# A change to a kernel

A Trainium2 kernel in Tile. Each change is traced through the code before it is run; then its result is given, and at the end why.

## The inputs

From the reference program:

~~~python
D_MODEL = 2048
BATCH = 1
SEQ = 256
DEPTH = 1
DEC_BATCH = 8
DEC_SEQ = 1
PAST_LEN = 2048
PAGE_SIZE = 128
H_A = 8
CH_A = D_MODEL // (2 * H_A)
W_A = H_A * CH_A
CHUNK = 128
H_B = 8
DK_B = D_MODEL // (2 * H_B)
DV_B = DK_B
W_B = H_B * DV_B
RET_CHUNK = 128
ROPE_THETA = 10000.0
IN_COLS = 2 * W_A + 4 * W_B
N_MEM = 256
H_X = 4
DH_X = D_MODEL // H_X
D_FF = 4 * D_MODEL
EPS = 1e-6
kernel_name = "hymba_gmlp_retnet_memxattn_step"
_first_inputs = setup_inputs
_narrow_inputs = setup_inputs
~~~

The reference program's inputs, by name, type and shape:

~~~text
x_prompt: float32 [1, 256, 2048]
x_sample: float32 [8, 1, 2048]
mem_prompt: float32 [1, 256, 2048]
cache_mem_k: float32 [1, 8, 256, 4, 512]
cache_mem_v: float32 [1, 8, 256, 4, 512]
state_ret: float32 [1, 8, 8, 128, 128]
norm1_g: float32 [1, 2048]
w_in: float32 [1, 2048, 6144]
sgu_norm_g: float32 [1, 1024]
sgu_w_s: float32 [1, 8, 128, 128]
sgu_b: float32 [1, 8, 128]
ret_gn_g: float32 [1, 1024]
w_out: float32 [1, 2048, 2048]
norm2_g: float32 [1, 2048]
mem_norm_g: float32 [1, 2048]
w_cq: float32 [1, 2048, 2048]
w_ck: float32 [1, 2048, 2048]
w_cv: float32 [1, 2048, 2048]
w_co: float32 [1, 2048, 2048]
norm3_g: float32 [1, 2048]
w_ff1: float32 [1, 2048, 8192]
w_ff2: float32 [1, 8192, 2048]
final_norm_g: float32 [2048]
~~~

## The kernel

This version passes the check below. Parts that the changes do not touch are left out, as marked.

~~~python
from collections import deque
import concourse.bass as bass
import concourse.tile as tile
from concourse import mybir
F32 = mybir.dt.float32
F32R = mybir.dt.float32r
AF = mybir.ActivationFunctionType
ALU = mybir.AluOpType
T = 264
NS = 8
EPS = 1e-6
NSLOT = 27
TOK = ((8, 128), (136, 128), (0, 8))
N_RAW = 6
# ... lines 15 to 20 stand in the diff
GAMMA = [1.0 - 2.0 ** (-5 - h) for h in range(8)]
def build(tc, I, O):
    nc = tc.nc
    pe, act, dve, gp, sp = nc.tensor, nc.scalar, nc.vector, nc.gpsimd, nc.sync
    cst = tc.tile_pool(name="cst", bufs=1)
    wpool = tc.tile_pool(name="wpool", bufs=1)
    spool = tc.tile_pool(name="spool", bufs=1)
    tpool = tc.tile_pool(name="tpool", bufs=1)
    psum = tc.tile_pool(name="psum", bufs=1, space=bass.MemoryType.PSUM)
    with cst as cst, wpool as wpool, spool as spool, tpool as tpool, psum as psum:
        with tc.manual_schedule():
            _emit(nc, pe, act, dve, gp, sp, cst, wpool, spool, tpool, psum, I, O)
def _emit(nc, pe, act, dve, gp, sp, cst, wpool, spool, tpool, psum, I, O):
# ... lines 34 to 49 stand in the diff
    grow = cst.tile([96, 128], F32, name="grow")
    gcol = cst.tile([128, 96], F32, name="gcol")
    ones = cst.tile([128, 256], F32, name="ones")
    neghalf = cst.tile([128, 4], F32, name="neghalf")
    kdec = cst.tile([128, 16], F32, name="kdec")
    onehot = cst.tile([128, 256], F32R, name="onehot")
    w00 = cst.tile([8, 8], F32, name="w00")
    halfgn = cst.tile([128, 8], F32, name="halfgn")
    def gain(base, k):
        return gcol[:, base + k:base + k + 1]
    def rsqrt(out, in_, n):
        p = in_.shape[0]
        gp.tensor_tensor(out=out, in0=in_, in1=neghalf[0:p, 0:n], op=ALU.pow)
# ... lines 63 to 65 left out
    def group_act(w, row0, col0, nk, opnd, evict, pre=None):
        st = {}
        def mm(ci, hi, lo):
            if ci == 0:
                st["ps"] = [bank([128, T], "acc") for _ in range(4)]
            for m in range(4):
                for k in range(2):
                    kt = 2 * ci + k
                    xh, xl = opnd(kt)
                    a = hi[:, k, m * 128:(m + 1) * 128]
                    b = lo[:, k, m * 128:(m + 1) * 128]
                    ps = st["ps"][m][:]
# ... lines 78 to 83 stand in the diff
                pre=pre[ci] if pre and ci in pre else None,
                post=(lambda: evict(st["ps"])) if ci == nk // 2 - 1 else None))
    def group_mem(w, col0, opnd, evict):
        st = {}
        def mm(ci, hi, lo):
            if ci == 0:
                st["ps"] = [bank([128, 512], "acc") for _ in range(2)]
            for tq in range(2):
                for k in range(2):
                    kt = 2 * ci + k
                    mh, ml = opnd(kt)
                    a = mh[:, tq * 128:(tq + 1) * 128]
                    b = ml[:, tq * 128:(tq + 1) * 128]
                    ps = st["ps"][tq][:]
# ... lines 98 to 103 stand in the diff
    tasks = deque()
    now = [0]
    rate = [1]
    def defer(gen, delay=1, front=False, lane=None):
        e = [now[0] + delay, gen, lane]
        if front:
            tasks.appendleft(e)
        else:
            tasks.append(e)
    def run_tasks():
        n = rate[0]
        done = []
        used = set()
        for e in list(tasks):
            if n == 0:
                break
            if e[2] is not None:
                if e[2] in used:
                    continue
                used.add(e[2])
# ... lines 124 to 136 stand in the diff
            for _ in e[1]:
                pass
    def transpose(out, in_):
        p = in_.shape[0]
        pe.transpose(out, in_, ident[0:p, 0:p])
    hT = [slot([128, 4, T], f"hT{g}") for g in range(4)]
    def split(hi, lo, src, scale=None):
        if scale is None:
            act.copy(hi, src)
            dve.tensor_tensor(out=lo, in0=src, in1=hi.bitcast(F32), op=ALU.subtract)
        else:
            act.activation(hi, src, AF.Copy, scale=scale)
            dve.scalar_tensor_tensor(out=lo, in0=src, scalar=scale, in1=hi.bitcast(F32),
                                     op0=ALU.mult, op1=ALU.subtract)
    class Stats:
# ... lines 152 to 157 stand in the diff
                self.first = False
            else:
                t = t264("sqt")
# ... lines 161 to 166 stand in the diff
            for i, (c0, n) in enumerate(TOK):
                pe.matmul(ps[0:n, i, :], lhsT=self.acc[:, c0:c0 + n], rhs=ones[:, 0:128], start=True, stop=True)
            dve.tensor_scalar(out=v[:, 0:2], in0=ps[:, 0:2, 0], scalar1=EPS, scalar2=None, op0=ALU.add)
# ... lines 170 to 175 stand in the diff
            ps = misc([128, T], "rsb")
            for i, (c0, n) in enumerate(TOK):
                d = tpool.tile([128, 128], F32, name="dg", tag="ex", bufs=3)
                dve.tensor_scalar(out=d[0:n, 0:n], in0=ident[0:n, 0:n], scalar1=r[0:n, i:i + 1], scalar2=None,
                                  op0=ALU.mult)
                pe.matmul(ps[:, c0:c0 + n], lhsT=ones[0:n, 128:256], rhs=d[0:n, 0:n], start=True, stop=True)
            o = tpool.tile([128, T], F32, name="rstd", tag="rstd", bufs=2)
            act.copy(o[:], ps[:])
            return o
    S = {}
    sp.dma_start(out=cmat[:], in_=I["c_mat"])
    xn, xs = [], []
    xsrc = I["x_prompt"].rearrange("b (t p) d -> p (b t) d", p=128)
    def load_x(s):
        x = slot([128, 2, 512], "xn")
        sp.dma_start(out=x[:], in_=xsrc[:, :, s * 512:(s + 1) * 512])
        xn.append(x)
        if s % 2 == 0:
            y = slot([8, 1024], "xs")
            sp.dma_start(out=y[:], in_=I["x_sample"][:, 0, s * 512:s * 512 + 1024])
            xs.append(y)
    load_x(0)
    for name, base, n in (("norm1_g", G_N1, 16), ("sgu_norm_g", G_SGU, 8), ("ret_gn_g", G_GN, 8),
                          ("norm2_g", G_N2, 16), ("mem_norm_g", G_MEM, 16), ("norm3_g", G_N3, 16)):
        act.dma_start(out=grow[base:base + n, :], in_=I[name].rearrange("o (r p) -> (o r) p", p=128))
# ... lines 201 to 208 left out
    zt = half("zt")
# ... lines 210 to 212 left out
    A = [(slot([128, 4, T], "xh", F32R), slot([128, 4, T], "xl", F32R)) for _ in range(4)]
    st1 = Stats()
    def opnd_of(tiles):
        return lambda kt: (tiles[kt // 4][0][:, kt % 4, :], tiles[kt // 4][1][:, kt % 4, :])
    def prep_x(s):
        for k in range(4):
            kt = 4 * s + k
            ps = misc([128, T], "xt")
            y = xs[s // 2]
            c = (s % 2) * 512 + k * 128
            transpose(ps[:, 0:8], y[:, c:c + 128])
# ... lines 224 to 230 stand in the diff
                                     op0=ALU.mult, op1=ALU.subtract)
            st1.add(h)
    def late_loads():
        rope = slot([128, 2, T], "rope")
        sp.dma_start(out=rope[:], in_=I["c_rope"].rearrange("p (a t) -> p a t", a=2))
        wsn = slot([128, 8, 128], "wsn")
        sp.dma_start(out=wsn[:], in_=I["sgu_w_s"].rearrange("o h i j -> i (o h) j"))
        bbc = slot([128, 8, 128], "bbc")
        sp.dma_start(out=bbc[:].rearrange("p h i -> p (h i)"),
                     in_=I["sgu_b"].rearrange("o h i -> (o h i)").partition_broadcast(128))
        gbc = slot([8, 1024], "gbc")
        sp.dma_start(out=gbc[:], in_=I["sgu_norm_g"].rearrange("o f -> (o f)").partition_broadcast(8))
# ... lines 243 to 279 stand in the diff
            def gen():
                for i, (c0, n) in enumerate(TOK):
                    tp = misc([n, 512], "tp")
                    for m in range(4):
                        transpose(tp[:, m * 128:(m + 1) * 128], ge[:, m, c0:c0 + n])
                    act.activation(S["vn"][i][:, g * 512:(g + 1) * 512], tp[:], AF.Copy, scale=0.5,
                                   accum_out=S["vsum"][i][0:n, g:g + 1])
                    yield
            defer(gen())
            if g == 1:
                defer(ln_gen(), 2)
# ... lines 291 to 294 left out
    def ln_gen():
        for i in range(3):
            x = S["vn"][i]
            p = x.shape[0]
            sm = S["vsum"][i]
            mu = small([128, 1], "mu")
            dve.tensor_scalar(out=mu[0:p, :], in0=sm[0:p, 0:1], scalar1=sm[0:p, 1:2], scalar2=1.0 / 1024,
                              op0=ALU.add, op1=ALU.mult)
            dve.tensor_scalar(out=x[:], in0=x[:], scalar1=mu[0:p, :], scalar2=None, op0=ALU.subtract)
            jk = slot([p, 1024], "jk")
            ss = small([128, 1], "ss")
            act.activation(jk[:], x[:], AF.Square, accum_out=ss[0:p, :])
            va = small([128, 1], "va")
            dve.tensor_scalar(out=va[0:p, :], in0=ss[0:p, :], scalar1=1.0 / 1024, scalar2=EPS,
                              op0=ALU.mult, op1=ALU.add)
            rs = small([128, 1], "rs")
            rsqrt(rs[0:p, :], va[0:p, :], 1)
            dve.tensor_scalar(out=x[:], in0=x[:], scalar1=rs[0:p, :], scalar2=None, op0=ALU.mult)
# ... lines 313 to 319 stand in the diff
        S["wst"] = wst
        for q in range(2):
            tp = misc([128, 4, 128], "tp")
            for h in range(4):
                transpose(tp[:, h, :], S["wsn"][:, q * 4 + h, :])
            dve.tensor_tensor(out=wst[:, q * 4:q * 4 + 4, :], in0=tp[:],
                              in1=trilt.unsqueeze(1).broadcast_to([128, 4, 128]), op=ALU.mult)
            yield
        dg = cst.tile([8, 8, 8], F32, name="dg")
# ... lines 329 to 333 left out
    def spatial_gen(h):
        vn = S["vn"]
        c = slice(h * 128, (h + 1) * 128)
        ps = misc([128, T], "spp")
# ... lines 338 to 341 left out
        o = S["spat"][h // 4][:, h % 4, :]
        dve.scalar_tensor_tensor(
            out=o[:, 8:T].rearrange("p (q i) -> p q i", q=2),
            in0=ps[:, 8:T].rearrange("p (q i) -> p q i", q=2), scalar=gain(G_SGU, h),
            in1=S["bbc"][:, h, :].unsqueeze(1).broadcast_to([128, 2, 128]), op0=ALU.mult, op1=ALU.add)
        dve.tensor_scalar(out=o[:, 0:8], in0=ps[:, 0:8], scalar1=gain(G_SGU, h),
                          scalar2=S["bbc"][:, h, 0:1], op0=ALU.mult, op1=ALU.add)
        yield
    mix = []
    def ev_u(g):
# ... lines 352 to 367 stand in the diff
            o = slot([128, 4, T], which)
# ... lines 369 to 383 stand in the diff
            vt = slot([128, 4, T], "vt")
            S.setdefault("v", []).append(vt)
            for m in range(4):
                dve.tensor_tensor(out=vt[:, m, :], in0=ps[m][:], in1=S["rs1"][:], op=ALU.mult)
            if g == 0:
                S["state"] = {}
                load_state(0)
            for h in range(4 * g, 4 * g + 4):
                defer(ret_gen(h))
        return ev
    def load_state(h):
        if h < 8:
            t = slot([128, 8, 128], "state")
            sp.dma_start(out=t[:], in_=I["state_ret"][0, :, h].rearrange("b d e -> d b e"))
            d = tpool.tile([128, 256], F32, name="dec", tag="ex", bufs=3)
            sp.dma_start(out=d[:], in_=I["c_dec"][:, h * 256:(h + 1) * 256])
            S["state"][h] = (t, d)
    def ret_gen(h):
        g, m = h // 4, h % 4
        qt, kt, vt = S["q"][g][:, m, :], S["k"][g][:, m, :], S["v"][g][:, m, :]
        load_state(h + 1)
        st, dec = S["state"].pop(h)
        def row(name):
            return tpool.tile([128, 384], F32, name=name, tag="st", bufs=6)
        kn, vn = row("kn"), row("vn")
        for src, dst in ((kt, kn), (vt, vn)):
            tp = misc([128, 384], "tp")
            for i, (c0, n) in enumerate(TOK):
                transpose(tp[0:n, i * 128:(i + 1) * 128], src[:, c0:c0 + n])
            if dst is kn:
                for i in range(2):
                    act.activation(kn[:, i * 128:(i + 1) * 128], tp[:, i * 128:(i + 1) * 128], AF.Copy,
                                   scale=kdec[:, i * 8 + h:i * 8 + h + 1])
            else:
                act.copy(vn[:, 0:256], tp[:, 0:256])
            act.copy(dst[0:8, 256:384], tp[0:8, 256:384])
        yield
        sc = misc([128, 384], "sc")
        pe.matmul(sc[:, 0:256], lhsT=kt[:, 8:136], rhs=qt[:, 8:T], start=True, stop=True)
        pe.matmul(sc[:, 256:384], lhsT=kt[:, 136:T], rhs=qt[:, 136:T], start=True, stop=True)
        sm = row("sm")
        dve.tensor_tensor(out=sm[:, 0:256], in0=sc[:, 0:256], in1=dec[:], op=ALU.mult)
        dve.tensor_tensor(out=sm[:, 256:384], in0=sc[:, 256:384], in1=dec[:, 0:128], op=ALU.mult)
        pp = misc([128, 128], "pp")
        for i in range(2):
            c = slice(i * 128, (i + 1) * 128)
# ... lines 430 to 436 stand in the diff
            dve.tensor_tensor(out=bd[0:8, :].rearrange("p (b e) -> p b e", b=4),
                              in0=vn[0:8, 256:384].unsqueeze(1).broadcast_to([8, 4, 128]),
                              in1=ident[0:8, i * 4:i * 4 + 4].unsqueeze(2).broadcast_to([8, 4, 128]), op=ALU.mult)
            op = misc([128, 4, 128], "op")
            pe.matmul(op[:], lhsT=kn[0:8, 256:384], rhs=bd[0:8, :], start=True, stop=True)
# ... lines 442 to 448 stand in the diff
        rp = misc([128, 3, 128], "rp")
        pe.matmul(rp[:, 0, :], lhsT=sm[:, 0:128], rhs=vn[:, 0:128], start=True, stop=True)
        pe.matmul(rp[:, 1, :], lhsT=sm[:, 128:256], rhs=vn[:, 0:128], start=True, stop=False)
# ... lines 452 to 458 stand in the diff
        for i, (c0, n) in enumerate(TOK):
            act.activation(rn[0:n, i * 128:(i + 1) * 128], rp[0:n, i, :], AF.Copy, accum_out=s1[0:n, i:i + 1])
        nm = small([128, 3], "gnm")
        dve.tensor_scalar(out=nm[:], in0=s1[:], scalar1=-1.0 / 128, scalar2=None, op0=ALU.mult)
        for i, (c0, n) in enumerate(TOK):
            act.activation(jk[0:n, i * 128:(i + 1) * 128], rn[0:n, i * 128:(i + 1) * 128], AF.Square,
                           bias=nm[0:n, i:i + 1], accum_out=s2[0:n, i:i + 1])
        va, rs = small([128, 3], "gva"), small([128, 3], "grs")
        dve.tensor_scalar(out=va[:], in0=s2[:], scalar1=1.0 / 128, scalar2=EPS, op0=ALU.mult, op1=ALU.add)
        rsqrt(rs[:], va[:], 3)
        for i, (c0, n) in enumerate(TOK):
            y = rn[0:n, i * 128:(i + 1) * 128]
            dve.tensor_scalar(out=y, in0=y, scalar1=nm[0:n, i:i + 1], scalar2=rs[0:n, i:i + 1],
                              op0=ALU.add, op1=ALU.mult)
        yield
        tp = misc([128, T], "tp")
        for i, (c0, n) in enumerate(TOK):
            transpose(tp[:, c0:c0 + n], rn[0:n, i * 128:(i + 1) * 128])
        act.activation(vt, tp[:], AF.Copy, scale=halfgn[:, h:h + 1])
        yield
    def ev_g(g):
        def ev(ps):
            if g == 0:
# ... lines 482 to 497 stand in the diff
            if g == 0:
# ... lines 499 to 514 stand in the diff
        src = I["mem_prompt"].rearrange("b (t p) d -> p (b t) d", p=128)
        ss = small([128, 2, 4], "mss")
        pend = []
        def load(s):
            t = slot([128, 2, 512], "memn")
            sp.dma_start(out=t[:], in_=src[:, :, s * 512:(s + 1) * 512])
            pend.append(t)
        load(0)
        yield
        for s in range(4):
# ... lines 525 to 527 left out
            for tq in range(2):
                jk = half("mjk")
                act.activation(jk[:], t[:, tq, :], AF.Square, accum_out=ss[:, tq, s:s + 1])
            mh, ml = slot([128, 4, 256], "memh", F32R), slot([128, 4, 256], "meml", F32R)
            memop.append((mh, ml))
            for k in range(4):
                kt = 4 * s + k
                tp = misc([128, 256], "tp")
# ... lines 536 to 547 left out
    oT = {}
    kvq = deque()
# ... lines 550 to 552 left out
    def kv_fill():
        while kv_next[0] < len(kv_list) and len(kvq) < KV_AHEAD:
            w, h, b = kv_list[kv_next[0]]
            t = slot([128, 2, 512], "kv")
            sp.dma_start(out=t[:], in_=I[w][0, b, :, h, :].rearrange("(t p) d -> p t d", p=128))
            kvq.append(t)
            kv_next[0] += 1
    def ev_cq(h):
        def ev(ps):
            if h == 0:
                S["qs"] = [slot([128, 1024], "qs", F32R) for _ in range(2)]
                zt = half("zt")
                dve.memset(zt[:], 0.0)
                for q in S["qs"]:
                    for i in range(2):
                        act.copy(q[:, i * 512:(i + 1) * 512], zt[:])
                sel = cst.tile([128, 8], F32R, name="sel")
                dve.tensor_tensor(out=sel[:], in0=ident[:, 0:8], in1=ident[:, 32:40], op=ALU.add)
                S["sel"] = sel
                kv_fill()
            q = slot([128, 4, T], "qx")
            qx.append(q)
            for m in range(4):
                dve.tensor_tensor(out=q[:, m, :], in0=ps[m][:], in1=S["st2r"][:], op=ALU.mult)
            defer(sample_gen(h), 1, lane="kv")
        return ev
    def get_o(h):
        if h not in oT:
            oT[h] = (slot([128, 4, T], "oh", F32R), slot([128, 4, T], "ol", F32R))
        return oT[h]
    def sample_gen(h):
        qs = S["qs"][h // 2][:, (h % 2) * 512:(h % 2) * 512 + 512]
        tp = misc([8, 512], "tp")
        for m in range(4):
            transpose(tp[:, m * 128:(m + 1) * 128], qx[h][:, m, 0:8])
        act.copy(qs[0:8, :], tp[:])
        dve.tensor_tensor(out=qs[32:40, :], in0=tp[:], in1=qs[0:8, :].bitcast(F32), op=ALU.subtract)
        sc = small([128, 2, 8], "scs")
        yield
        for b in range(8):
            kv_fill()
            kc = kvq.popleft()
            qb = misc([128, 512], "qb")
            pe.matmul(qb[:], lhsT=S["sel"][:, b:b + 1].broadcast_to([128, 128]), rhs=qs, start=True, stop=True)
            for i in range(2):
                jk = half("kjk")
# ... lines 599 to 602 left out
        tp = misc([8, 256], "tp")
# ... lines 604 to 607 left out
        tp = misc([128, 16], "tp")
        for i in range(2):
            transpose(tp[:, i * 8:(i + 1) * 8], p[0:8, i * 128:(i + 1) * 128])
        pt = small([128, 2, 8], "pts")
        act.copy(pt[:], tp[:].rearrange("p (i b) -> p i b", i=2))
        yield
        acc = bank([128, 512], "vacc")
        for b in range(8):
            kv_fill()
            vc = kvq.popleft()
            w0 = half("w0")
            act.activation(w0[:], vc[:, 0, :], AF.Copy, scale=pt[:, 0, b:b + 1])
            w = half("w1")
            dve.scalar_tensor_tensor(out=w[:], in0=vc[:, 1, :], scalar=pt[:, 1, b:b + 1], in1=w0[:],
                                     op0=ALU.mult, op1=ALU.add)
            wr = slot([128, 2, 512], "wr", F32R)
            act.copy(wr[:, 0, :], w[:])
            gp.tensor_tensor(out=wr[:, 1, :], in0=w[:], in1=wr[:, 0, :].bitcast(F32), op=ALU.subtract)
            kv_fill()
            yield
            for i in range(2):
                pe.matmul(acc[:], lhsT=onehot[:, 128 - b:256 - b], rhs=wr[:, i, :],
                          start=(b == 0 and i == 0), stop=(b == 7 and i == 1))
        os_ = half("os")
        act.copy(os_[0:8, :], acc[0:8, :])
        yield
        tp = misc([128, 4, 8], "tp")
        for m in range(4):
            transpose(tp[:, m, :], os_[0:8, m * 128:(m + 1) * 128])
        oh, ol = get_o(h)
        split(oh[:, :, 0:8], ol[:, :, 0:8], tp[:])
    def softmax(s, n):
        mx = small([128, 1], "mx")
        dve.tensor_reduce(out=mx[0:n, :], in_=s, op=ALU.max, axis=mybir.AxisListType.X)
        nb = small([128, 1], "nb")
        dve.tensor_scalar(out=nb[0:n, :], in0=mx[0:n, :], scalar1=-XSCALE, scalar2=None, op0=ALU.mult)
        ex = tpool.tile([128, 256], F32, name="ex", tag="ex", bufs=3)
        sm = small([128, 1], "sm")
        act.activation(ex[0:n, :], s, AF.Exp, scale=XSCALE, bias=nb[0:n, :], accum_out=sm[0:n, :])
        rc = small([128, 1], "rc")
        dve.reciprocal(rc[0:n, :], sm[0:n, :])
        dve.tensor_scalar(out=ex[0:n, :], in0=ex[0:n, :], scalar1=rc[0:n, :], scalar2=None, op0=ALU.mult)
        return ex
    def ev_mem(which, h):
        def ev(ps):
            n = slot([128, 2, 512], which)
# ... lines 654 to 660 stand in the diff
                S["mv"] = n
                defer(prompt_gen(h, S["mk"], n), 1, front=True)
        return ev
    def prompt_gen(h, mk, mv):
        kT = slot([128, 4, 256], "kT")
        for j in range(2):
            tp = misc([128, 2, 256], "tp")
            for k in range(2):
                for tq in range(2):
                    c = (2 * j + k) * 128
                    transpose(tp[:, k, tq * 128:(tq + 1) * 128], mk[:, tq, c:c + 128])
            act.copy(kT[:, 2 * j:2 * j + 2, :], tp[:])
            yield
        ps = []
        for tq in range(2):
# ... lines 676 to 679 left out
            ps.append(softmax(sc[:], 128))
            yield
        tp = misc([128, 2, 256], "tp")
        for mt in range(2):
            for tq in range(2):
                transpose(tp[:, mt, tq * 128:(tq + 1) * 128], ps[tq][:, mt * 128:(mt + 1) * 128])
        pT = slot([128, 2, 256], "pT")
        act.copy(pT[:], tp[:])
        yield
        oh, ol = get_o(h)
        for d in range(4):
            op = misc([128, 256], "op")
            for mt in range(2):
                pe.matmul(op[:], lhsT=mv[:, mt, d * 128:(d + 1) * 128], rhs=pT[:, mt, :],
                          start=(mt == 0), stop=(mt == 1))
            split(oh[:, d, 8:T], ol[:, d, 8:T], op[:])
            yield
    ffb = {}
    def ev_ff1(b, g):
# ... lines 699 to 711 stand in the diff
        def ev(ps):
            last = b == 7
            if last and g == 0:
                S["st4"] = Stats()
                S["y"] = [[slot([128, 1024], "y") for _ in range(2)] for _ in range(3)]
            for m in range(4):
                h = hT[g][:, m, :]
                dve.tensor_tensor(out=h, in0=h, in1=ps[m][:], op=ALU.add)
            if not last:
                return
            gh = slot([128, 4, T], "gh")
# ... lines 723 to 726 left out
            def gen():
                for i, (c0, n) in enumerate(TOK):
                    tp = misc([n, 512], "tp")
                    for m in range(4):
                        transpose(tp[:, m * 128:(m + 1) * 128], gh[:, m, c0:c0 + n])
                    act.copy(S["y"][i][g // 2][0:n, (g % 2) * 512:(g % 2) * 512 + 512], tp[:])
                    yield
            defer(gen())
        return ev
    W = I["w_in"][0]
# ... lines 737 to 739 left out
    for i, (w, c0) in enumerate(order):
# ... lines 741 to 743 left out
        ev = ev(g) if ev else ev_rope(w, g)
        pre = None
# ... lines 746 to 752 stand in the diff
    for g in range(4):
        group_act(I["w_out"][0], 0, g * 512, 16, opnd_of(opb), ev_res(g, opc, "st2", G_N2, "h1"))
    n_out = len(chunks)
    for g in range(4):
        group_act(I["w_cq"][0], 0, g * 512, 16, opnd_of(opc), ev_cq(g))
    n_cq = len(chunks)
    for h in range(4):
        group_mem(I["w_ck"][0], h * 512, opnd_of(memop), ev_mem("mk", h))
        group_mem(I["w_cv"][0], h * 512, opnd_of(memop), ev_mem("mv", h))
# ... lines 762 to 776 left out
    def emit_dma(i):
        t = wpool.tile([128, 2, 512], F32, name="w", tag="w", bufs=N_RAW)
        sp.dma_start(out=t[:], in_=chunks[i]["src"])
        raws[i] = t
    def emit_cast(i):
        raw = raws.pop(i)
        hi = wpool.tile([128, 2, 512], F32R, name="wh", tag="wh", bufs=N_CAST)
        lo = wpool.tile([128, 2, 512], F32R, name="wl", tag="wl", bufs=N_CAST)
        act.copy(hi[:], raw[:])
        dve.tensor_tensor(out=lo[:], in0=raw[:], in1=hi[:].bitcast(F32), op=ALU.subtract)
        casts[i] = (hi, lo)
# ... lines 788 to 794 stand in the diff
                emit_dma(nd)
                nd += 1
        if i == n_in - 40:
            rate[0] = 2
        if i == n_in:
            flush()
            rate[0] = 1
            defer(mem_gen(), 2)
        if i == n_out:
            rate[0] = 2
        if i == n_mem:
            flush()
        if i == n_co:
            del qx[:]
        if ck["pre"] is not None:
            ck["pre"]()
        while nd < min(n, i + PF + 1):
            emit_dma(nd)
            nd += 1
        while nca < min(n, i + LEAD + 1):
# ... lines 815 to 825 stand in the diff
        pe.matmul(ps[0:nt, :], lhsT=st.acc[:, c0:c0 + nt], rhs=ones[:, 0:128], start=True, stop=True)
        v = small([128, 1], "fv")
        dve.tensor_scalar(out=v[0:nt, :], in0=ps[0:nt, 0:1], scalar1=EPS, scalar2=None, op0=ALU.add)
        r = small([128, 1], "fr")
        rsqrt(r[0:nt, :], v[0:nt, :], 1)
        for j in range(2):
            y = S["y"][i][j][0:nt, :]
            if j == 0:
                act.activation(y, y, AF.Copy, scale=r[0:nt, :])
            else:
                dve.tensor_scalar(out=y, in0=y, scalar1=r[0:nt, :], scalar2=None, op0=ALU.mult)
            if i < 2:
                dst = O["y_prompt"][0, i * 128:(i + 1) * 128, j * 1024:(j + 1) * 1024]
            else:
                dst = O["y_sample"][:, 0, j * 1024:(j + 1) * 1024]
# ... lines 841 to 844 left out
_OUTS = [("y_prompt", (1, 256, 2048)), ("y_sample", (8, 1, 2048)), ("mem_k", (1, 1, 256, 4, 512)),
         ("mem_v", (1, 1, 256, 4, 512)), ("state_p", (1, 1, 8, 128, 128)), ("state_s", (1, 8, 8, 128, 128)),
         ("chunk_v", (1, 8, 1, 8, 128))]
def _constants():
    import numpy as np
    f = np.float32
    eye = np.eye(128, dtype=f)
    idx = np.arange(128)
    tril_t = (idx[None, :] >= idx[:, None]).astype(f)
    pos = np.concatenate([np.full(8, 2048.0), np.arange(256)]).astype(f)
# ... lines 855 to 861 stand in the diff
    kd = np.concatenate([np.exp(lg[None, :] * (255 - idx)[:, None]), np.exp(lg[None, :] * (127 - idx)[:, None])], 1)
    return {"c_mat": np.concatenate([eye, tril_t, np.tile(np.eye(8, dtype=f).reshape(1, 64), (128, 1))], axis=1), "c_rope": rope.astype(f),
            "c_dec": dec.reshape(128, 2048).astype(f), "c_kd": kd.astype(f)}
def kernel(**inputs):
# ... lines 866 to 869 left out
    arrays, I, O = {}, {}, {}
    data = {k: _np.ascontiguousarray(inputs[k]) for k in _INS}
    data.update({k: _np.ascontiguousarray(v) for k, v in _constants().items()})
    for name, a in data.items():
        arrays[f"in_{name}_dram"] = a
        I[name] = nc.dram_tensor(f"in_{name}_dram", a.shape, mybir.dt.from_np(a.dtype), kind="ExternalInput").ap()
    for name, shape in _OUTS:
        O[name] = nc.dram_tensor(f"out_{name}_dram", shape, F32, kind="ExternalOutput").ap()
# ... lines 878 to 881 left out
~~~

## The check

Each version is built for the chip and then run in the instruction-level simulator with its race detector on. The run must end, and the outputs must be finite and agree with the reference within bounds. A version can fail by a data race, a semaphore race, a deadlock, NaN or inf, wrong values, a read of memory that it has not written, or a refusal by the build. The simulator fills memory that was never written with NaN and refuses most reads of bytes that still belong to an earlier tile. Tile gives a tile its slot at its first write; tiles of one tag take their slots in the order in which the code first writes them, while other ready work may be reordered; a deadlock over slots is found when the kernel is built.

## Change 1, to the kernel above

~~~diff
--- before.py
+++ after.py
@@ -15,6 +15,7 @@
 N_CAST = 4
 PF = 7
 LEAD = 2
+STEP = 3
 GELU_C = 0.7978845608028654
 XSCALE = 512.0 ** -0.5
 G_N1, G_SGU, G_GN, G_N2, G_MEM, G_N3, G_FIN = 0, 16, 24, 32, 48, 64, 80
@@ -34,16 +35,16 @@
     def slot(shape, name, dt=F32):
         return spool.tile(shape, dt, name=name, tag="s", bufs=NSLOT)
     def t264(name="t"):
-        return tpool.tile([128, T], F32, name=name, tag="t", bufs=8)
+        return tpool.tile([128, T], F32, name=name, tag="t", bufs=9)
     def small(shape, name):
         return tpool.tile(shape, F32, name=name, tag="sm" if len(shape) < 3 or shape[2] < 8 or shape[1] < 8 else "smb",
                           bufs=24 if len(shape) < 3 or shape[2] < 8 or shape[1] < 8 else 2)
     def half(name, dt=F32):
         return tpool.tile([128, 512], dt, name=name, tag="hf", bufs=3)
     def bank(shape, name):
-        return psum.tile(shape, F32, name=name, tag="mm", bufs=6)
+        return psum.tile(shape, F32, name=name, tag="mm", bufs=5)
     def misc(shape, name):
-        return psum.tile(shape, F32, name=name, tag="ms", bufs=2)
+        return psum.tile(shape, F32, name=name, tag="ms", bufs=3)
     cmat = cst.tile([128, 320], F32, name="cmat")
     ident, trilt = cmat[:, 0:128], cmat[:, 128:256]
     bmask = cmat[:, 256:320].rearrange("p (b c) -> p b c", b=8)
@@ -78,6 +79,7 @@
                     pe.matmul(ps, lhsT=a, rhs=xh, start=(kt == 0), stop=False)
                     pe.matmul(ps, lhsT=a, rhs=xl, start=False, stop=False)
                     pe.matmul(ps, lhsT=b, rhs=xh, start=False, stop=(kt == nk - 1))
+                yield
         for ci in range(nk // 2):
             chunks.append(dict(
                 src=w_src(w, row0 + ci * 256, col0), mm=mm, ci=ci,
@@ -98,6 +100,7 @@
                     pe.matmul(ps, lhsT=a, rhs=hi[:, k, :], start=(kt == 0), stop=False)
                     pe.matmul(ps, lhsT=a, rhs=lo[:, k, :], start=False, stop=False)
                     pe.matmul(ps, lhsT=b, rhs=hi[:, k, :], start=False, stop=(kt == 15))
+                    yield
         for ci in range(8):
             chunks.append(dict(src=w_src(w, ci * 256, col0), mm=mm, ci=ci, pre=None,
                                post=(lambda: evict(st["ps"])) if ci == 7 else None))
@@ -124,13 +127,20 @@
             if e[0] > now[0]:
                 continue
             try:
-                next(e[1])
-                e[0] = now[0] + 1
+                d = next(e[1])
+                e[0] = now[0] + (d or STEP)
             except StopIteration:
                 done.append(e)
             n -= 1
         for e in done:
             tasks.remove(e)
+    stores = deque()
+    def store(dst, src, delay=8):
+        stores.append((now[0] + delay, dst, src))
+    def run_stores(force=False):
+        while stores and (force or stores[0][0] <= now[0]):
+            _, dst, src = stores.popleft()
+            sp.dma_start(out=dst, in_=src)
     def flush():
         while tasks:
             e = tasks.popleft()
@@ -152,6 +162,7 @@
         def __init__(self):
             self.acc = tpool.tile([128, T], F32, name="sq", tag="sq", bufs=2)
             self.first = True
+            self.r = None
         def add(self, x):
             if self.first:
                 gp.tensor_tensor(out=self.acc[:], in0=x, in1=x, op=ALU.mult)
@@ -161,6 +172,8 @@
                 gp.tensor_tensor(out=t[:], in0=x, in1=x, op=ALU.mult)
                 gp.tensor_tensor(out=self.acc[:], in0=self.acc[:], in1=t[:], op=ALU.add)
         def column(self):
+            if self.r is not None:
+                return self.r
             ps = misc([128, 3, 128], "msq")
             v = small([128, 3], "msv")
             dve.memset(v[:], 1.0)
@@ -170,6 +183,7 @@
             dve.tensor_scalar(out=v[0:8, 2:3], in0=ps[0:8, 2, 0:1], scalar1=EPS, scalar2=None, op0=ALU.add)
             r = small([128, 3], "msr")
             rsqrt(r[:], v[:], 3)
+            self.r = r
             return r
         def rstd(self):
             r = self.column()
@@ -224,7 +238,7 @@
             for tq in range(2):
                 transpose(ps[:, 8 + tq * 128:136 + tq * 128], xn[s][:, tq, k * 128:(k + 1) * 128])
             h = hT[s][:, k, :]
-            act.copy(h, ps[:])
+            dve.tensor_copy(h, ps[:])
             xh, xl = A[s][0][:, k, :], A[s][1][:, k, :]
             act.activation(xh, ps[:], AF.Copy, scale=gain(G_N1, kt))
             dve.scalar_tensor_tensor(out=xl, in0=ps[:], scalar=gain(G_N1, kt), in1=xh.bitcast(F32),
@@ -243,37 +257,37 @@
         sp.dma_start(out=w00[:], in_=I["sgu_w_s"][0, :, 0, 0].partition_broadcast(8))
         sp.dma_start(out=kdec[:], in_=I["c_kd"])
         S.update(rope=rope, wsn=wsn, bbc=bbc, gbc=gbc)
-    def stats1():
-        def gen():
-            S["rs1"] = st1.rstd()
-            tab = slot([128, 4, T], "tab")
-            r = S["rs1"]
-            for a in range(2):
-                gp.tensor_tensor(out=tab[:, a, :], in0=S["rope"][:, a, :], in1=r[:], op=ALU.mult)
-                dve.tensor_scalar(out=tab[:, 2 + a, :], in0=tab[:, a, :], scalar1=128.0 ** -0.5, scalar2=None,
-                                  op0=ALU.mult)
-            S["tab"] = tab
-        for _ in [gen()]:
-            pass
-    def gelu2(z):
-        s2 = t264("g2")
-        act.activation(s2[:], z[:], AF.Square)
-        w = t264("gw")
-        dve.tensor_scalar(out=w[:], in0=s2[:], scalar1=0.044715, scalar2=1.0, op0=ALU.mult, op1=ALU.add)
-        u = t264("gu")
-        gp.tensor_tensor(out=u[:], in0=w[:], in1=z[:], op=ALU.mult)
-        th = t264("gt")
-        act.activation(th[:], u[:], AF.Tanh, scale=GELU_C)
-        return th
+    def tables():
+        S["rs1"] = st1.rstd()
+        tab = slot([128, 4, T], "tab")
+        for a in range(2):
+            gp.tensor_tensor(out=tab[:, a, :], in0=S["rope"][:, a, :], in1=S["rs1"][:], op=ALU.mult)
+            dve.tensor_scalar(out=tab[:, 2 + a, :], in0=tab[:, a, :], scalar1=128.0 ** -0.5, scalar2=None,
+                              op0=ALU.mult)
+        S["tab"] = tab
+    R4 = range(4)
+    def normed(ps):
+        z = [t264("z") for _ in R4]
+        for m in R4:
+            dve.tensor_tensor(out=z[m][:], in0=ps[m][:], in1=S["rs1"][:], op=ALU.mult)
+        return z
+    def gelu2(ps, out):
+        z = normed(ps)
+        w = [t264("gw") for _ in R4]
+        for m in R4:
+            act.activation(w[m][:], z[m][:], AF.Square)
+        for m in R4:
+            dve.tensor_scalar(out=w[m][:], in0=w[m][:], scalar1=0.044715, scalar2=1.0, op0=ALU.mult, op1=ALU.add)
+            gp.tensor_tensor(out=w[m][:], in0=w[m][:], in1=z[m][:], op=ALU.mult)
+        for m in R4:
+            act.activation(w[m][:], w[m][:], AF.Tanh, scale=GELU_C)
+        for m in R4:
+            dve.scalar_tensor_tensor(out=out(m, z), in0=w[m][:], scalar=1.0, in1=z[m][:], op0=ALU.add, op1=ALU.mult)
+        return z
     def ev_vA(g):
         def ev(ps):
             ge = slot([128, 4, T], "ge")
-            for m in range(4):
-                z = t264("z")
-                dve.tensor_tensor(out=z[:], in0=ps[m][:], in1=S["rs1"][:], op=ALU.mult)
-                th = gelu2(z)
-                dve.scalar_tensor_tensor(out=ge[:, m, :], in0=th[:], scalar=1.0, in1=z[:],
-                                         op0=ALU.add, op1=ALU.mult)
+            gelu2(ps, lambda m, z: ge[:, m, :])
             if g == 0:
                 S["vn"] = [slot([128, 1024], "vn0"), slot([128, 1024], "vn1"), slot([8, 1024], "vns")]
                 S["vsum"] = [small([128, 2], "vsum") for _ in range(3)]
@@ -313,7 +327,7 @@
             if i == 2:
                 cv = slot([8, 1024], "cv")
                 dve.tensor_tensor(out=cv[:], in0=x[:], in1=S["gbc"][:], op=ALU.mult)
-                sp.dma_start(out=O["chunk_v"].rearrange("a b c h f -> (a b c) (h f)"), in_=cv[:])
+                store(O["chunk_v"].rearrange("a b c h f -> (a b c) (h f)"), cv[:])
             yield
     def ws_gen():
         wst = slot([128, 8, 128], "wst")
@@ -352,16 +366,12 @@
         def ev(ps):
             mh, ml = slot([128, 4, T], "mh", F32R), slot([128, 4, T], "ml", F32R)
             mix.append((mh, ml))
-            for m in range(4):
-                z = t264("z")
-                dve.tensor_tensor(out=z[:], in0=ps[m][:], in1=S["rs1"][:], op=ALU.mult)
-                th = gelu2(z)
-                u = t264("u")
-                dve.scalar_tensor_tensor(out=u[:], in0=th[:], scalar=1.0, in1=z[:], op0=ALU.add, op1=ALU.mult)
-                p = t264("p")
-                dve.scalar_tensor_tensor(out=p[:], in0=u[:], scalar=0.5, in1=S["spat"][g][:, m, :],
+            z = gelu2(ps, lambda m, z: z[m][:])
+            for m in R4:
+                dve.scalar_tensor_tensor(out=z[m][:], in0=z[m][:], scalar=0.5, in1=S["spat"][g][:, m, :],
                                          op0=ALU.mult, op1=ALU.mult)
-                split(mh[:, m, :], ml[:, m, :], p[:])
+            for m in R4:
+                split(mh[:, m, :], ml[:, m, :], z[m][:])
         return ev
     def ev_rope(which, g):
         def ev(ps):
@@ -369,15 +379,16 @@
             S.setdefault(which, []).append(o)
             tab = S["tab"]
             ta = 0 if which == "q" else 2
-            for m in range(4):
-                zs = t264("zs")
-                act.copy(zs[0:64, :], ps[m][64:128, :])
-                act.copy(zs[64:128, :], ps[m][0:64, :])
-                a = t264("ra")
-                dve.tensor_tensor(out=a[:], in0=ps[m][:], in1=tab[:, ta, :], op=ALU.mult)
-                b = t264("rb")
-                gp.tensor_tensor(out=b[:], in0=zs[:], in1=tab[:, ta + 1, :], op=ALU.mult)
-                gp.tensor_tensor(out=o[:, m, :], in0=a[:], in1=b[:], op=ALU.add)
+            z = [t264("z") for _ in R4]
+            a = [t264("ra") for _ in R4]
+            for m in R4:
+                act.copy(z[m][:], ps[m][:])
+                dve.tensor_tensor(out=a[m][:], in0=ps[m][:], in1=tab[:, ta, :], op=ALU.mult)
+            for m in R4:
+                for lo, hi in ((0, 64), (64, 0)):
+                    gp.tensor_tensor(out=o[lo:lo + 64, m, :], in0=z[m][hi:hi + 64, :],
+                                     in1=tab[hi:hi + 64, ta + 1, :], op=ALU.mult)
+                gp.tensor_tensor(out=o[:, m, :], in0=o[:, m, :], in1=a[m][:], op=ALU.add)
         return ev
     def ev_v(g):
         def ev(ps):
@@ -430,7 +441,7 @@
             pe.matmul(pp[:], lhsT=kn[:, c], rhs=vn[:, c], start=(i == 0), stop=(i == 1))
         so = half("so")
         act.copy(so[:, 0:128], pp[:])
-        sp.dma_start(out=O["state_p"][0, 0, h], in_=so[:, 0:128])
+        store(O["state_p"][0, 0, h], so[:, 0:128])
         yield
         for i in range(2):
             bd = half("bd")
@@ -442,7 +453,7 @@
             dve.scalar_tensor_tensor(out=st[:, i * 4:i * 4 + 4, :], in0=st[:, i * 4:i * 4 + 4, :],
                                      scalar=GAMMA[h], in1=op[:], op0=ALU.mult, op1=ALU.add)
             yield
-        sp.dma_start(out=O["state_s"][0, :, h].rearrange("b d e -> d b e"), in_=st[:])
+        store(O["state_s"][0, :, h].rearrange("b d e -> d b e"), st[:])
         qm = small([128, 8, 8], "qm")
         gp.tensor_tensor(out=qm[:], in0=qt[:, 0:8].unsqueeze(2).broadcast_to([128, 8, 8]), in1=bmask, op=ALU.mult)
         yield
@@ -452,7 +463,7 @@
         pe.matmul(rp[:, 1, :], lhsT=sm[:, 256:384], rhs=vn[:, 128:256], start=False, stop=True)
         for b in range(8):
             pe.matmul(rp[0:8, 2, :], lhsT=qm[:, b, :], rhs=st[:, b, :], start=(b == 0), stop=(b == 7))
-        rn, jk = row("rn"), row("gjk")
+        rn, jk = kn, sm
         s1, s2 = small([128, 3], "gs1"), small([128, 3], "gs2")
         dve.memset(s1[:], 0.0)
         dve.memset(s2[:], 0.0)
@@ -482,16 +493,15 @@
                 flush()
             mh, ml = slot([128, 4, T], "mh", F32R), slot([128, 4, T], "ml", F32R)
             mix.append((mh, ml))
-            for m in range(4):
-                z = t264("z")
-                dve.tensor_tensor(out=z[:], in0=ps[m][:], in1=S["rs1"][:], op=ALU.mult)
-                th = t264("th")
-                act.activation(th[:], z[:], AF.Tanh, scale=0.5)
-                s = t264("sg")
-                dve.scalar_tensor_tensor(out=s[:], in0=th[:], scalar=1.0, in1=z[:], op0=ALU.add, op1=ALU.mult)
-                p = t264("p")
-                gp.tensor_tensor(out=p[:], in0=s[:], in1=S["v"][g][:, m, :], op=ALU.mult)
-                split(mh[:, m, :], ml[:, m, :], p[:])
+            z = normed(ps)
+            w = [t264("gw") for _ in R4]
+            for m in R4:
+                act.activation(w[m][:], z[m][:], AF.Tanh, scale=0.5)
+            for m in R4:
+                dve.scalar_tensor_tensor(out=w[m][:], in0=w[m][:], scalar=1.0, in1=z[m][:], op0=ALU.add, op1=ALU.mult)
+                gp.tensor_tensor(out=w[m][:], in0=w[m][:], in1=S["v"][g][:, m, :], op=ALU.mult)
+            for m in R4:
+                split(mh[:, m, :], ml[:, m, :], w[m][:])
         return ev
     def ev_res(g, dst, st, gbase, name):
         def ev(ps):
@@ -499,16 +509,19 @@
                 S[st] = Stats()
             oh, ol = slot([128, 4, T], name + "h", F32R), slot([128, 4, T], name + "l", F32R)
             dst.append((oh, ol))
-            for m in range(4):
+            for m in R4:
                 h = hT[g][:, m, :]
                 dve.tensor_tensor(out=h, in0=h, in1=ps[m][:], op=ALU.add)
+            for m in R4:
+                h = hT[g][:, m, :]
                 split(oh[:, m, :], ol[:, m, :], h, gain(gbase, g * 4 + m))
                 S[st].add(h)
             if g == 3:
                 def gen():
+                    S[st].column()
+                    yield 4
                     S[st + "r"] = S[st].rstd()
-                    yield
-                defer(gen(), 1, front=True)
+                defer(gen(), 6, front=True)
         return ev
     memop = []
     def mem_gen():
@@ -654,7 +667,7 @@
             for tq in range(2):
                 act.activation(n[:, tq, :], ps[tq][:], AF.Copy, scale=S["rsm"][:, tq:tq + 1])
             dst = O["mem_k"] if which == "mk" else O["mem_v"]
-            sp.dma_start(out=dst[0, 0, :, h, :].rearrange("(t p) d -> p t d", p=128), in_=n[:])
+            store(dst[0, 0, :, h, :].rearrange("(t p) d -> p t d", p=128), n[:])
             if which == "mk":
                 S["mk"] = n
             else:
@@ -699,13 +712,14 @@
         def ev(ps):
             rh, rl = slot([128, 4, T], "rh", F32R), slot([128, 4, T], "rl", F32R)
             ffb.setdefault(b, []).append((rh, rl))
-            for m in range(4):
-                r = t264("r")
-                dve.scalar_tensor_tensor(out=r[:], in0=ps[m][:], scalar=0.0, in1=S["st3r"][:],
+            r = [t264("r") for _ in R4]
+            for m in R4:
+                dve.scalar_tensor_tensor(out=r[m][:], in0=ps[m][:], scalar=0.0, in1=S["st3r"][:],
                                          op0=ALU.max, op1=ALU.mult)
-                p = t264("p")
-                act.activation(p[:], r[:], AF.Square)
-                split(rh[:, m, :], rl[:, m, :], p[:])
+            for m in R4:
+                act.activation(rh[:, m, :], r[m][:], AF.Square)
+                act.activation(r[m][:], r[m][:], AF.Square)
+                dve.tensor_tensor(out=rl[:, m, :], in0=r[m][:], in1=rh[:, m, :].bitcast(F32), op=ALU.subtract)
         return ev
     yT = {}
     def ev_ff2(b, g):
@@ -746,7 +760,7 @@
         if i == 0:
             pre = {0: lambda: (load_x(1), load_x(2), prep_x(0), load_x(3), prep_x(1)),
                    2: lambda: (prep_x(2), late_loads()), 4: lambda: prep_x(3),
-                   7: stats1}
+                   6: st1.column, 7: tables}
         group_act(W, 0, c0, 16, opnd_of(A), ev, pre)
     opb, opc, opd, ope = mix, [], [], []
     n_in = len(chunks)
@@ -788,7 +802,6 @@
     nd = nca = 0
     n = len(chunks)
     for i in range(n):
-        now[0] = i
         ck = chunks[i]
         if i == 0:
             while nd < 3:
@@ -815,11 +828,14 @@
             emit_cast(nca)
             nca += 1
         hi, lo = casts.pop(i)
-        ck["mm"](ck["ci"], hi, lo)
-        if ck["post"] is not None:
-            ck["post"]()
-        run_tasks()
+        for j, _ in enumerate(ck["mm"](ck["ci"], hi, lo)):
+            now[0] = 4 * i + j
+            if j == 3 and ck["post"] is not None:
+                ck["post"]()
+            run_tasks()
+            run_stores()
     flush()
+    run_stores(True)
     st = S["st4"]
     for i, (c0, nt) in enumerate(TOK):
         ps = misc([128, 128], "fin")
@@ -855,7 +871,7 @@
     freqs = (10000.0 ** (-np.arange(64, dtype=np.float64) / 64)).astype(f)
     ang = (freqs[:, None] * pos[None, :]).astype(f).astype(np.float64)
     cos, sin = np.cos(ang).astype(f), np.sin(ang).astype(f)
-    rope = np.concatenate([np.concatenate([cos, cos]), np.concatenate([-sin, sin])], axis=1)
+    rope = np.concatenate([np.concatenate([cos, cos]), np.concatenate([sin, -sin])], axis=1)
     lg = np.log(1.0 - 2.0 ** (-5.0 - np.arange(8)))
     diff = np.arange(256)[None, :] - idx[:, None]
     dec = np.where(diff[:, None, :] >= 0, np.exp(lg[None, :, None] * np.maximum(diff, 0)[:, None, :]), 0.0)
~~~

### Trace

1. The hunks, in order.
 - `STEP = 3` is new.
 - Tag "t" goes from 8 to 9 buffers; "mm" from 6 to 5 and "ms" from 2 to 3 PSUM banks.
 - `group_act.mm` and `group_mem.mm` become generators.
 - `run_tasks` takes a delay from each yield; `store`/`run_stores` queue output DMAs.
 - `Stats` caches `self.r`.
 - `prep_x` copies on VectorE.
 - `tables`, `normed` and `gelu2` replace `stats1` and the old `gelu2`; ev_vA, ev_u, ev_rope, ev_g, ev_res and ev_ff1 are batched over m.
 - ret_gen stores late and reuses kn, sm as rn, jk.
 - `pre` gains index 6.
 - The main loop steps the generators; `rope` signs are swapped.

2. PSUM. 5 + 3 = 8 banks, the eight of 2 KiB per partition that the Trainium skill's PSUM page gives. A `group_act` holds 4 accumulators; `vacc` in sample_gen is a fifth and lives across yields. During w_ck/w_cv, `group_mem` holds 2 more per group. With vacc live and a group's 4, all 5 are full; the next group's first matmul waits for the eviction just emitted. Could vacc block? Tile slots rotate over free ones: the next group needs 4 free, and 5 less vacc leaves 4. The vacc of the next sample_gen needs one more: `lane="kv"` lets only one of them run at a time in `run_tasks`. That holds if each generator's acc is finished before the next starts, which the lane gives: `used` is local to one call, but the first entry in list order takes the lane even while delayed, if the `used.add` precedes the `e[0] > now[0]` test, which it does. Closed.

3. Matmul steps. `group_act.mm` yields after each m: j = 0..3, four yields. `group_mem.mm` yields inside `k`: 2 x 2 = 4. In both, j == 3 follows the last matmul (m = 3, or tq = 1, k = 1), so `post` runs after every `stop=True` matmul of the chunk. `if ci == 0` allocates before any use. The generator's body runs fully: after the fourth yield the loop asks again and it ends. Closed.

4. Time. `now[0] = 4 * i + j`; the first trip i = 0 gives 0..3. `now[0]` stays at the previous value during `pre`, post-flush and the conditions, harmless. `d = next(e[1])` yields None for a bare `yield`, so `STEP` = 3; `yield 4` gives 4. `e[0]` exists as before.

5. Order of producers among tasks. Old spacing: a task with delay 1 ran once per chunk; now every 3 quarter chunks, with `n = rate[0]` tasks per quarter. Tasks therefore run faster in chunk terms (4 calls per chunk). `ev_g` at g == 0 calls `flush()`; i == n_in and n_mem flush too. ev_u reads `S["spat"]` written by spatial_gen; the lines that order it are left out in part.

6. ev_res's g == 3 task: `defer(gen(), 6, front=True)`. The post runs at 4i+3; the task is due at 4i+9, that is chunk i+2, j = 1. First `column()`, then `yield 4`, next at 4i+13 (chunk i+3, j = 1). `S["st2r"]` is read by ev_cq(0) at the post of ci = 7 of its group: chunk i+8. `front=True` puts it first in the list, and rate is at least 1, so it is served when due unless a later front task is before it. For st3r, ev_ff1 reads in a group of 8 chunks or more: same margin. The final flush is not needed for it. Closed.

7. `defer(gen(), 6...)` and flush at i == n_in. The last ev_res of w_out is at n_out - 1, and `flush` at n_mem comes later. For "st2" nothing precedes. Closed.

8. `Stats.column` is cached; `st1.column` at pre 6 and `tables` at 7. `st1.add` calls come from prep_x(0..3) at 0, 0, 2, 4, all before 6, so the cache is complete. In ev_res, `column()` comes after all 16 adds: `S[st].add(h)` in g = 3 runs before `defer`. The "small" r sits in tag "sm", 24 buffers: for st2 it spans 4 quarter steps. If other tasks took "sm" tiles between, Tile would still keep a tile until its last reader, so program order decides waiting (or a cyclic wait), not values. A cyclic wait would need the writer of a later "sm" tile to precede r's last reader with all 24 held: between them few allocate. Final: `st.acc` is used directly, not the cache.

9. `normed` takes 4 "t" tiles, `gelu2` 4 more: 8 of 9. In ev_vA all eight are freed by the end. In ev_g: z 4, w 4. In ev_rope z 4, a 4. In ev_ff1 4. `Stats.add` takes one, `sqt`; ev_res uses one at a time. The first writes inside `normed` are in order, then w. Nothing needs a tenth while holding eight. Growth is 264 x 4 = 1056 bytes for one buffer.

10. `gelu2(ps, lambda m, z: z[m][:])` in ev_u: out equals in1, elementwise in place with the same pattern, on VectorE. fp32 `scalar_tensor_tensor` with two inputs reads and writes the same offset; no overlap shift. ev_u's factor: u * 0.5 * spat, as before.

11. `gp.tensor_tensor(out=w, in0=w, in1=z)` all SBUF: legal, and GpSimd touches no PSUM. In ev_rope, `act.copy(z[m][:], ps[m][:])` moves PSUM to SBUF, then GpSimd reads `z[m][hi:hi+64]` and `tab[hi:hi+64, ta + 1]` and writes `o[lo:lo+64]`. Inputs share start partition 64, output starts at 0. Does GpSimd permit an output start unlike the inputs'? The skill's text gives core k its own 16 partitions for native work, with operand starts carried per access pattern; it states no ban. ScalarE did the same shift before.

12. The follow-up `gp.tensor_tensor(out=o, in0=o, in1=a)` reads partitions that different Q7 cores wrote in the preceding instruction. The GPSIMD page says consecutive Pool instructions are no barrier between cores. Tile generates the semaphores for tracked RAW dependencies, though `tc.manual_schedule()` sets only the order here; the passing code's chain `b` then `o` rested on the same tracking.

13. Rope values. Old: out[0:64] = ps[0:64]·cos + ps[64:128]·(−sin), row 0..63 of tab. New: tab rows 64..127 multiply z[64:128] for out[0:64]; the new table has rows 64.. = −sin, so −sin. out[64:128] = z[0:64]·tab[0:64] = +sin. Same. `tab` also carries the scaled copy at 2 + a; `tables` scales it. rs1 is column-broadcast over partitions, so the row swap is harmless.

14. ret_gen: `rn = kn`, `jk = sm`. Reads of kn: `pp` matmul and `op` matmul with kn[0:8, 256:384], all earlier. sm is read by the rp matmuls, before jk's Square writes. rn is written for `n` rows from rp: `rn[0:8, 256:384]`, after `op`. vn is untouched. Closed; a generator now makes 3 "st" tiles rather than 5.

15. Late stores: does anything rewrite a source before its deferred read is emitted? The stores on `so` hold "hf" (3 buffers) for 8 quarters. That raises the question of how many ret_gens run at once, which the new `STEP` sets.

16. Interleaving. ev_v does `defer(ret_gen(h))` for four h, with no lane. Before, a served task was due again at the next call, so at rate 1 the first list entry ran alone and at rate 2 the first two. Now a served task is due 3 quarters later. At rate 1, with A, B, C, D in the list: A at t, B at t+1, C at t+2, A at t+3. At rate 2 (from `n_in - 40`) two start per quarter, so D starts as well. `load_state(h + 1)` in A's start supplies B's state, so nothing stops B or C from starting.

17. Count tag "st", `bufs=6`. First step of each: kn and vn are written. A, B, C take 2 + 2 + 2 = 6. At t+3 A writes `sm` (`row("sm")`), the seventh. Which of the six is free? vn is read by the rp matmuls, and kn now lives until the last transpose since `rn = kn`; both lie behind A's own sm, because rp reads `sm`. B and C each need an sm too, behind A's in tag order. No release can come. If an older task fills one turn, A and B reach 3 + 3 = 6 and C's kn is the seventh once the older task ends; its ScalarE write then sits ahead of the ScalarE work by which A would finish.

18. Old code for comparison: two at once peaked at kn, vn, sm twice = 6, and kn was freed after the `op` matmul before rn. Three at once never happened. `flush()` at ev_g cannot undo starts already emitted, and the w_in groups give 32 quarters each after ev_v.

19. Weighing. The values and banks of the rewritten evictions come out the same. The "st" count fails on the printed lines at both rates: seven rows wanted, six slots, with every holder behind the waiter. The "hf" stores add a second squeeze. The forecast is a deadlock over slots, found while the kernel is built.

Verdict before the run: it deadlocks (chance of passing: 8 in 100).

### Result

The version deadlocked.

~~~text
DeadlockException: Deadlock detected!
Tile qm_2671 (needed by I-2672, InstTensorTensor from kernel.py::458) is waiting for a slot of tag 'smb' of pool 'tpool' (bufs=2); all of that tag's slots are held by qm_2659, qm_2661.
Tile kn_2474 (needed by I-2480, InstActivation from kernel.py::426) is waiting for a slot of tag 'st' of pool 'tpool' (bufs=6); all of that tag's slots are held by kn_2411, kn_2430, kn_2455, vn_2412, vn_2431, vn_2456.
Tile pp_2507 (needed by I-2508, InstMatmult from kernel.py::441) is waiting for a slot of tag 'ms' of pool 'psum' (bufs=3); all of that tag's slots are held by sc_2501, tp_2476, tp_2483.
Tile dec_2453 (needed by I-2454, InstDMACopy from kernel.py::410) is waiting for a slot of tag 'ex' of pool 'tpool' (bufs=3); all of that tag's slots are held by dec_2389, dec_2409, dec_2428.
If the tiles on a line above must be live at the same time, raise bufs= for their tag or give some of them another tag.
  line 894, in kernel: with tile.TileContext(nc) as tc:
~~~

## Trying a fix

Steps 16 and 17 found it: no lane bounds `ret_gen`. Here three generators' kn and vn fill the six "st" slots, and a fourth wants kn_2474. Two alternating lanes cap rows at six. Step 15's `so` stores are emitted only by `run_stores`; if a `flush` ran three `ret_gen` without it, the unsent ones would exhaust "hf".

~~~diff
--- before.py
+++ after.py
@@ -146,5 +146,5 @@
             e = tasks.popleft()
             for _ in e[1]:
-                pass
+                run_stores(True)
     def transpose(out, in_):
         p = in_.shape[0]
@@ -401,5 +401,5 @@
                 load_state(0)
             for h in range(4 * g, 4 * g + 4):
-                defer(ret_gen(h))
+                defer(ret_gen(h), lane=f"ret{h % 2}")
         return ev
     def load_state(h):
~~~

Two generators hold six "st" rows, two qm tiles and, with the prefetch, three dec tiles; a third starts only after one ends. Two pending `so` tiles leave one "hf" slot for `bd`, and a flush no longer accumulates unsent stores. Remaining risks are the 27 "s" slots held by delayed state and mem stores, and the order of spatial_gen after ln_gen, which likely rests on left-out defers. The known counts fit, so a pass is more likely than not. Chance of passing: 74 in 100.

The patched version deadlocked.

~~~text
DeadlockException: Deadlock detected!
Tile ol_6557 (needed by I-6559, InstTensorTensor from kernel.py::156) is waiting for a slot of tag 's' of pool 'spool' (bufs=27); all of that tag's slots are held by h1h_4729, h1h_5044, h1h_5314, h1h_5584, h1l_4730, h1l_5045, h1l_5315, h1l_5585, hT0_81, hT1_82, hT2_83, hT3_84, kv_6462, kv_6497, memh_4467, memh_4585, memh_4703, memh_4848, meml_4468, meml_4586, meml_4704, meml_4849, oh_6556, qs_5876, qs_5877, qx_5890, qx_6229.
Tile wh_6681 (needed by I-6683, InstTensorCopy from kernel.py::799) is waiting for a slot of tag 'wh' (without tag= or offset=, a tile's tag is its name) of pool 'wpool' (bufs=4); all of that tag's slots are held by wh_6507, wh_6541, wh_6593, wh_6643.
If the tiles on a line above must be live at the same time, raise bufs= for their tag or give some of them another tag.
  line 894, in kernel: with tile.TileContext(nc) as tc:
~~~

### A second try, on top of the first

The row deadlock is gone; it hid another. All 27 "s" slots are counted: hT 4, h1 8, mem 8, qs 2, qx 2, kv 2, oh 1. `sample_gen(0)` already wants `ol`. Once a step per chunk, it now steps every three quarters through `STEP`, so it ends with only two qx written, in the third w_cq group, where every h1 tile is still needed. The blocked VectorE cannot release casts, so wh_6681 waits too. The h1 tiles leave only during the fourth group. The first sample must therefore start after ev_cq(3), 96 quarters after ev_cq(0). Its lane, taken even while delayed, holds back the others. Delaying only the start also keeps `wr` out of the full groups and leaves `STEP` alone.

~~~diff
--- before.py
+++ after.py
@@ -588,5 +588,5 @@
             for m in range(4):
                 dve.tensor_tensor(out=q[:, m, :], in0=ps[m][:], in1=S["st2r"][:], op=ALU.mult)
-            defer(sample_gen(h), 1, lane="kv")
+            defer(sample_gen(h), 97 if h == 0 else 1, lane="kv")
         return ev
     def get_o(h):
~~~

In the fourth w_cq group the tag holds hT 4, h1 8, mem 8, qs 2, qx 3 and kv 2, exactly 27, with nothing else wanted until h1 leaves. In the mem groups the count recounts to at most about 26, and the flush at `n_mem` finishes any late sample. Remaining risks are yields in left-out lines that shift these peaks, the feed-forward slots behind them, and the unseen order of the spatial tasks. Chance of passing: 66 in 100.

The patched version passed the check.

The run confirms both patches together; the patched version was not run on a chip. They cure both slot faults, giving up the fourfold overlap of `ret_gen` and sample work beside `w_cq`. Yielding 4 in `sample_gen` would also restore one step per chunk; that was not run. The `flush` hunk is not proven alone. "must therefore start after ev_cq(3)" is unproven: that start suffices. The forecast's 26 guesses at left-out yields.

## Why change 1 failed

Two rules decide it, both from the stated slot order. A tile waits while its tag is full, and the build deadlocks if every release that could free a slot stands behind the waiter. Before the change a served task was due again at the next call, so at `rate[0] = 2` the first two generators ran on ahead of the others. After it a served generator rests three quarters, and the fourth generator's `kn` comes before the first one's `sm`.

The second fault is the same rule in tag `s`: a paced task must not ask for a long-lived tile while the tag is full and the last reads of every tile that holds a slot stand behind that request. One step per chunk had kept the first sample's output tiles back until the h1 tiles were leaving.

On a chip. The build stops while the instructions are being ordered, so no program exists and nothing reaches a chip.

The trace in hindsight. Step 16 decided the first fault: delayed tasks let later generators start, and at rate 2 "D starts as well". Step 17 is false for this run in "At t+3 A writes `sm` (`row("sm")`), the seventh": the seventh is the fourth generator's `kn_2474`, and `sm` comes after it. Its three-generator count at rate 1 also gives a cycle, not run. Step 19's "seven rows wanted, six slots" holds. Neither message names a tile of tag `hf`, so the squeeze of steps 15 and 19 was not seen. Step 5 saw that tasks run faster in chunk terms, but its count stopped before tag `s`, where the second fault lay. Step 5 rested on left-out lines, as did the rate at the time of `ev_v`; the id spacing makes rate 2 likely. The patched version passed with the spatial tasks as they were.

To carry over. When a scheduler change alters the delay between a generator's steps, recount per tag against `bufs` in both directions: how many generators can start before the first takes its next step, and whether a generator that now finishes sooner asks for long-lived tiles while the running groups still hold theirs.
